# A change to a kernel

A Trainium2 kernel in Tile. Each change is traced through the code before it is run; then its result is given, and at the end why.

## The inputs

From the reference program:

~~~python
D_MODEL = 1024
BATCH = 1
SEQ = 512
DEPTH = 2
WINDOWS = (128, 512, 2048)
DILATIONS = (1, 4, 16)
N_GROUPS = 3
HEADS_PER_GROUP = 8
HEAD_DIM = 128
N_ATTN_HEADS = N_GROUPS * HEADS_PER_GROUP
ATTN_OUT_WIDTH = HEADS_PER_GROUP * HEAD_DIM
QKV_WIDTH = N_GROUPS * 3 * HEADS_PER_GROUP * HEAD_DIM
NUM_BUCKETS = 32
MAX_DISTANCE = 2048
LRU_WIDTH = D_MODEL
LRU_BLOCKS = 4
LRU_BLOCK_WIDTH = LRU_WIDTH // LRU_BLOCKS
LRU_CONV_WIDTH = 4
LRU_C = 8.0
D_FF = 3 * D_MODEL
FFN_CONV_WIDTH = 3
RMS_EPS = 1e-6
NEG_INF = -1e30
N_ATTN_LAYERS = (DEPTH + 1) // 2
N_LRU_LAYERS = DEPTH // 2
kernel_name = "hybrid_dilated_attn_rglru_convffn"
_drawn_inputs = setup_inputs
def setup_inputs(seed: int = 0) -> dict:
    key = jax.random.key(seed)
    ks = jax.random.split(key, 32)
    f32 = jnp.float32
    nrm = lambda k, shape, s: jax.random.normal(k, shape, f32) * s
    gain = lambda k: 1.0 + 0.05 * jax.random.normal(k, (DEPTH, D_MODEL), f32)
    a_target = jax.random.uniform(ks[20], (N_LRU_LAYERS, LRU_WIDTH), f32, 0.9, 0.999)
    p = a_target ** (1.0 / LRU_C)
    lam = jnp.log(p) - jnp.log1p(-p)
    return {
        "x": nrm(ks[0], (BATCH, SEQ, D_MODEL), 1.0),
        "norm_mix_pre": gain(ks[1]),
        "norm_mix_post": gain(ks[2]),
        "norm_ffn_pre": gain(ks[3]),
        "norm_ffn_post": gain(ks[4]),
        "rel_bias": nrm(ks[5], (NUM_BUCKETS, N_ATTN_HEADS), 0.5),
        "attn_w_qkv": nrm(ks[6], (N_ATTN_LAYERS, D_MODEL, QKV_WIDTH), D_MODEL ** -0.5),
        "attn_w_o": nrm(ks[7], (N_ATTN_LAYERS, ATTN_OUT_WIDTH, D_MODEL), ATTN_OUT_WIDTH ** -0.5),
        "lru_w_in": nrm(ks[8], (N_LRU_LAYERS, D_MODEL, 2 * LRU_WIDTH), D_MODEL ** -0.5),
        "lru_conv_w": nrm(ks[9], (N_LRU_LAYERS, LRU_CONV_WIDTH, LRU_WIDTH), LRU_CONV_WIDTH ** -0.5),
        "lru_conv_b": nrm(ks[10], (N_LRU_LAYERS, LRU_WIDTH), 0.02),
        "lru_ga_w": nrm(ks[11], (N_LRU_LAYERS, LRU_BLOCKS, LRU_BLOCK_WIDTH, LRU_BLOCK_WIDTH), LRU_BLOCK_WIDTH ** -0.5),
        "lru_ga_b": nrm(ks[12], (N_LRU_LAYERS, LRU_BLOCKS, LRU_BLOCK_WIDTH), 0.02),
        "lru_gx_w": nrm(ks[13], (N_LRU_LAYERS, LRU_BLOCKS, LRU_BLOCK_WIDTH, LRU_BLOCK_WIDTH), LRU_BLOCK_WIDTH ** -0.5),
        "lru_gx_b": nrm(ks[14], (N_LRU_LAYERS, LRU_BLOCKS, LRU_BLOCK_WIDTH), 0.02),
        "lru_lambda": lam,
        "lru_w_out": nrm(ks[15], (N_LRU_LAYERS, LRU_WIDTH, D_MODEL), LRU_WIDTH ** -0.5),
        "ffn_w_up": nrm(ks[16], (DEPTH, D_MODEL, 2 * D_FF), D_MODEL ** -0.5),
        "ffn_conv_w": nrm(ks[17], (DEPTH, FFN_CONV_WIDTH, 2 * D_FF), FFN_CONV_WIDTH ** -0.5),
        "ffn_conv_b": nrm(ks[18], (DEPTH, 2 * D_FF), 0.02),
        "ffn_w_down": nrm(ks[19], (DEPTH, D_FF, D_MODEL), D_FF ** -0.5),
    }
def setup_inputs(seed=0):
    import zlib
    import numpy as np
    out = dict(_drawn_inputs(seed))
    spreads = {}
    factors = {'lru_ga_b': 28.589, 'lru_gx_b': 8.0}
    for name, (base, spread) in spreads.items():
        noise = np.random.default_rng([zlib.crc32(name.encode()), seed]).standard_normal(out[name].shape)
        drawn = base * np.exp(spread * noise) if base else spread * noise
        out[name] = __import__('jax').numpy.asarray(drawn.astype(out[name].dtype))
    for name, factor in factors.items():
        out[name] = (out[name] * factor).astype(out[name].dtype)
    return out
~~~

## The kernel

This version passes the check below. Parts that the changes do not touch are left out, as marked.

~~~python
import math
from contextlib import ExitStack
import numpy as np
import concourse.bass as bass
import concourse.tile as tile
from concourse import mybir
from concourse.masks import make_identity
from concourse._compat import with_exitstack
F32 = mybir.dt.float32
F32R = mybir.dt.float32r
I32 = mybir.dt.int32
AF = mybir.ActivationFunctionType
ALU = mybir.AluOpType
AX = mybir.AxisListType
P = 128
S = 512
D = 1024
KD = D // P
HEADS = 8
HD = 128
D_FF = 3 * D
EPS = 1e-6
NEG = -1e30
BUCKETS = 32
MAX_DISTANCE = 2048
SCALE = HD**-0.5
TOE = 384
W_UNITS = 8
RAW_BUFS = 2
SLOTS = {"gate": 1, "pair": 2}
ADDED = ("first", "sum", "first1", "sum1", "mix")
PIECES = {"first": 0, "first1": 0, "gate": 1}
GEN_BUFS = 29
TOE_BUFS = 3
CP_PAD = 8
WARM = 14
PAIRS = [([0, 1], False), ([2, 3], True), ([4, 5], True), ([6, 7], False), ([8, 9], False), ([10, 11], False)]
DOWN_FROM = 6
DOWN_UNITS = 2
DOWN_AT = (3, 5, 6, 7, 8, 9, 12, 13, 15, 16, 17, 18, 19, 22)
WIDE_STEPS = (1, 3, 1, 2)
TOKEN_PACE = (1, 1, 1, 1, 1, 1, 1, 1)
SHORT_ORDER = [
    ([0, 1], [0, 1, 2]), ([0], [3]), ([2, 3], [0]), ([1], [3]), ([2, 3], [1]), ([2], [2, 3]), ([3], [2, 3]),
]
LAST_ORDER = [
    ([0, 1], [0, 1, 2]), ([2], [0]), ([0], [3]), ([1], [3]), ([3], [0]), ([2, 3], [1]), ([2], [2, 3]), ([3], [2, 3]),
]
VALUE_STEPS = [("l", 1, 1), ("l", 2, 0), ("l", 2, 1), ("l", 3, 0), ("l", 3, 1), ("s", 0, 0)]
VALUE_STEPS += [("s", 0, 2), ("s", 0, 3), ("s", 1, 0), ("s", 1, 1), ("s", 1, 2), ("s", 1, 3)]
def _bucket(dist):
    max_exact = BUCKETS // 2
    d = np.maximum(dist, 1).astype(np.float64)
    large = max_exact + (
        np.log(d / max_exact) / np.log(MAX_DISTANCE / max_exact) * (BUCKETS - max_exact)
    ).astype(np.int32)
    large = np.minimum(large, BUCKETS - 1)
    return np.where(dist < max_exact, dist, large).astype(np.int32)
# ... lines 59 to 107 left out
):
    nc = tc.nc
    ctx.enter_context(tc.manual_schedule())
    cp = ctx.enter_context(tc.tile_pool(name="cp", bufs=1))
    twice = cp.tile([P, CP_PAD], F32, tag="pad", name="pad")
    htp = ctx.enter_context(tc.tile_pool(name="htp", bufs=1))
    wp = ctx.enter_context(tc.tile_pool(name="wp", bufs=W_UNITS))
    gp = ctx.enter_context(tc.tile_pool(name="gp", bufs=GEN_BUFS))
    sp = ctx.enter_context(tc.tile_pool(name="sp", bufs=8))
    pp = ctx.enter_context(tc.tile_pool(name="pp", bufs=8, space=bass.MemoryType.PSUM))
    dp = ctx.enter_context(tc.tile_pool(name="dp", bufs=1, space=bass.MemoryType.DRAM))
    uid = [0]
    def nm(s):
        uid[0] += 1
        return f"{s}{uid[0]}"
    def gen(dt=F32, s="g"):
        return gp.tile([P, 512], dt, tag="g", name=nm(s))
    def psum(s="ps"):
        return pp.tile([P, 512], F32, tag="ps", name=nm(s))
    def small(cols, s="s"):
        return sp.tile([P, cols], F32, tag=f"s{cols}", name=nm(s))
    mm = nc.tensor.matmul
    ident = cp.tile([P, P], F32, tag="ident", name="ident")
    make_identity(nc, ident)
    xs_sb = []
    def load_x(t, cuts=1, src=None):
        xt = htp.tile([P, D], F32, tag="x", name=nm("x"), bufs=8)
        n = D // cuts
        for i in range(cuts):
            c = slice(i * n, (i + 1) * n)
            nc.sync.dma_start(xt[:, c], (x[0, t * P : (t + 1) * P, :] if src is None else src)[:, c])
        return xt
    def gains(*srcs, eng=nc.gpsimd):
        g = cp.tile([P, 2, D], F32, tag="gain", name=nm("gain"))
        for i, (src, layer) in enumerate(srcs):
            row = src[layer]
            eng.dma_start(g[:, i, :], bass.AP(tensor=row.tensor, offset=row.offset, ap=[[0, P], [1, D]]))
        return [g[:, i, :] for i in range(2)]
    def split(hi, lo, raw):
        nc.scalar.activation(hi, raw, AF.Copy)
        nc.vector.tensor_tensor(lo, raw, hi.bitcast(F32), op=ALU.subtract)
    plan, splits = [], []
    state = {"raw": 0, "free": RAW_BUFS, "at": 0, "live": 0, "next": 0, "rows": False, "hold": False, "slots": 4}
    raws, units, late = {}, {}, []
    sides, first_tiles = [], []
    total = {"open": True, "tile": None, "cols": 0, "next": 0}
    finished, after, todo = set(), {}, {}
    def add(kind, kd, cols, srcs, behind=None, own=True):
        n = len(plan)
        plan.append((kind, kd, cols, srcs))
        todo[n] = 0
        if kind in ADDED:
            after[n] = behind
        if own:
            for j in range(PIECES.get(kind, 2)):
                split_next(n, j)
        return n
    def split_next(i, j):
        splits.append((i, j))
        todo[i] += 1
# ... lines 168 to 170 left out
        if kind in ("halves", "last"):
# ... lines 172 to 178 left out
        if kind in SLOTS:
# ... lines 180 to 184 left out
    def pump(limit=2, now=False):
        for _ in range(limit):
            i, j = splits[state["at"]] if state["at"] < len(splits) else (None, 0)
            if i in raws and state["live"] < W_UNITS:
# ... lines 189 to 192 left out
                hi, lo = (
                    wp.tile([P] + list(raw.shape[1:]), F32R, tag=t, name=nm("w" + t)) for t in ("hi", "lo")
# ... lines 195 to 211 left out
    def low_parts():
        for i, j, lo, raw, hi in late:
            nc.vector.tensor_tensor(lo, raw, hi.bitcast(F32), op=ALU.subtract)
            done_reading(i, j)
        late.clear()
    def done_reading(i, j):
        finished.add((i, j))
        todo[i] -= 1
        if todo[i]:
            return
        kind = plan[i][0]
        if kind in SLOTS:
            state["slots"] += SLOTS[kind]
        elif kind not in ADDED:
            state["free"] += 1
# ... lines 227 to 243 left out
    def add_up(i):
        kind, kd, cols, srcs = plan[i]
        if total["tile"] is None or total["cols"] != cols:
            total["cols"] = cols
            total["tile"] = cp.tile([P, 512 // cols, 4, cols], F32, tag="gain", name=nm("sum"))
# ... lines 249 to 259 left out
    def load():
        i = state["raw"]
        kind, kd, cols, srcs = plan[i]
        if kind in SLOTS:
            n = SLOTS[kind]
            raw = [htp.tile([P, kd // n, cols], F32, tag="x", name=nm("raw"), bufs=8) for _ in range(n)]
            state["slots"] -= n
        else:
            raw = wp.tile([P, kd, cols], F32, tag="raw", name=nm("raw"), bufs=RAW_BUFS)
# ... lines 269 to 286 left out
    def chunk():
        i = state["next"]
        state["next"] += 1
        return i
    def take(i, j):
        while (i, j) not in units:
            before = state["live"]
            pump(1, True)
            if before == state["live"]:
                low_parts()
                loads()
                pump(1, True)
            assert before != state["live"], (i, j, plan[i][0], state, splits[state["at"]], total["open"])
        if any((i, j) == key[:2] for key in late):
            low_parts()
        return units[i, j]
    def done(n=1):
        state["live"] -= n
    def side(steps, delay=1, late=False):
        sides.append([delay, steps, late])
    def tick():
        run_sides(False)
        if not state["hold"]:
            pump(1 if state["live"] >= W_UNITS - 2 else 2)
        if state["rows"]:
            low_parts()
            loads()
        run_sides(True)
    def run_sides(late):
        for s in list(sides):
            if s[2] != late:
                continue
            s[0] -= 1
            if s[0] <= 0:
                try:
                    s[0] = next(s[1])
                except StopIteration:
                    sides.remove(s)
    def drain():
        while sides:
            tick()
    def corner_of(w, i, c0):
        return w[i * 512 : i * 512 + 512, c0 : c0 + 256].rearrange("(k p) c -> p k c", p=P)
    def w_cols(w, c0, kind="feat", own=True):
        return add(kind, KD, 256, [(w[:, c0 : c0 + 256].rearrange("(k p) c -> p k c", p=P), KD)], own=own)
    def w_value(w, *cuts):
        for i in range(2):
            w_quarter("value", w, i, cuts)
    def w_quarter(kind, w, i, cuts, behind=None):
        rows = w[i * 512 : (i + 1) * 512, :]
        srcs = [(rows[:, c0 : c0 + n].rearrange("(k p) c -> p k c", p=P), n) for c0, n in cuts]
        return add(kind, 4, 512, srcs, behind)
    def w_rows(w, r0, kind="rows"):
        add(kind, 2, D, [(w[r0 : r0 + 256, :].rearrange("(k p) c -> p k c", p=P), 2)])
# ... lines 341 to 355 left out
        before.update(mix=(mix, 0), sum=(more, 0))
    PASSES = [(0, 0), (0, 1), (1, 0)]
    def mm3(dst, l, r, start, stop):
        for n, (a, b) in enumerate(PASSES):
            mm(dst, l[a], r[b], start=start and n == 0, stop=stop and n == 2)
    def rms(parts, before=None, after=None):
        ss, b, v, y, q = small(2), small(1), small(1), small(1), small(1)
        for i, h in enumerate(parts):
# ... lines 364 to 377 left out
    def root_table():
        one = small(1)
        nc.scalar.activation(one, ident[:, 0:1], AF.Sqrt)
    def halves(ap):
        return [ap[:, 0:512], ap[:, 512:1024]]
    def new_hT():
        return tuple(htp.tile([P, KD, S], F32R, tag=f"hT{i}", name=nm(f"hT{i}")) for i in range(2))
    def prenorm(t, hT, g, wait):
        xh, gh = halves(xs_sb[t]), halves(g)
        xs = [gen(s="xs") for _ in range(2)]
        def gained(i):
            nc.vector.tensor_tensor(xs[i], xh[i], gh[i], op=ALU.mult)
        y, q = rms(xh, lambda: gained(0), lambda: gained(1))
        for i in range(2):
            nc.vector.tensor_scalar(xs[i], xs[i], y, q, op0=ALU.mult, op1=ALU.mult)
        yield wait
        transposed(t, xs, hT)
    def transposed(t, xs, hT, parts=(0, 1)):
        for i in parts:
            ps = psum("tr")
            for k in range(4):
                nc.tensor.transpose(ps[:, k * P : (k + 1) * P], xs[i][:, k * P : (k + 1) * P], ident)
            ps3 = ps.rearrange("p (k c) -> p k c", k=4)
            hi = hT[0][:, 4 * i : 4 * i + 4, t * P : (t + 1) * P]
            lo = hT[1][:, 4 * i : 4 * i + 4, t * P : (t + 1) * P]
            nc.scalar.activation(hi, ps3, AF.Copy)
            nc.vector.tensor_tensor(lo, ps3, hi.bitcast(F32), op=ALU.subtract)
    def first_norm(tiles, g):
        n = len(tiles)
        ss, b, v, y, q = (small(2)[:, :n] for _ in range(5))
# ... lines 408 to 435 left out
        yield xs
    def postnorm(t, banks, g, final):
        xh, gh = halves(xs_sb[t]), halves(g)
        u = [gen(s="post") for _ in range(2)]
        def gained(i):
            nc.vector.tensor_tensor(u[i], banks[i], gh[i], op=ALU.mult)
        y, q = rms(banks, lambda: gained(0), lambda: gained(1))
        nc.vector.tensor_tensor(y, y, q, op=ALU.mult)
        for i in range(2):
            nc.vector.scalar_tensor_tensor(xh[i], u[i], y, xh[i], op0=ALU.mult, op1=ALU.add)
            if final:
                nc.sync.dma_start(out[0, t * P : (t + 1) * P, i * 512 : (i + 1) * 512], xh[i])
    def norms(t, banks, post_g, pre_g, hT, spill, extra):
        state["hold"] = t >= 2
        if extra:
# ... lines 451 to 461 left out
    def feat(W, hT, dst, n0, n1):
        for k in range(KD):
            mm3(
                dst[:, n0:n1],
                [w[:, k, :] for w in W],
                [h[:, k, n0:n1] for h in hT],
                k == 0,
                k == KD - 1,
            )
    def corner(hT, i, j):
        return lambda a: hT[a][:, 4 * i : 4 * i + 4, j * 256 : (j + 1) * 256]
    def token_sums(hT):
# ... lines 474 to 480 left out
        def make(pace):
            pace = iter(pace)
            prior, rest = None, []
            for name in (3, 2, 4, 1):
                hi, lo = (htp.tile([P, 4, 256], F32R, tag="x", name=nm("T"), bufs=8) for _ in range(2))
                made[name] = hi, lo
                parts = [(corner(hT, *ij)(x).bitcast(F32), sg) for ij, sg in terms_of[name] for x in range(2)]
                if name in (3, 1):
                    first = parts.pop(0)[0]
                    prior = [first[:, 2 * h : 2 * h + 2] for h in range(2)]
                r = [gen(s="run").rearrange("p (k c) -> p k c", k=2) for _ in range(2)]
                for h in range(2):
                    k = slice(2 * h, 2 * h + 2)
                    a = prior[h]
                    for b, sg in parts:
                        nc.vector.tensor_tensor(r[h], a, b[:, k], op=ALU.add if sg > 0 else ALU.subtract)
                        a = r[h]
                    nc.scalar.activation(hi[:, k], r[h], AF.Copy)
                    for f in rest:
                        f()
                    rest = [
                        lambda k=k, a=a, hi=hi, lo=lo: nc.vector.tensor_tensor(
                            lo[:, k], a, hi[:, k].bitcast(F32), op=ALU.subtract
                        )
                    ]
                    yield next(pace)
                prior = r
            rest[0]()
        return (lambda name: lambda a: made[name][a]), make
    def product(banks, act):
        i = chunk()
        while plan[i][0] == "first":
            i = chunk()
        for j in range(2):
            W = take(i, j)
            for u in range(2):
                for k in range(2):
                    for n, (a, b) in enumerate(PASSES):
                        mm(
                            banks[u],
                            act(a)[:, 2 * j + k, u * P : (u + 1) * P],
                            W[b][:, k, :],
                            start=(j, k, n) == (0, 0, 0),
                            stop=(j, k, n) == (1, 1, 2),
                        )
            done()
    def two(s="vq"):
        return [psum(s) for _ in range(2)]
    def each(dst, a, b, op):
        for u in range(2):
            nc.vector.tensor_tensor(dst[u], a[u], b[u], op=op)
    def feat_tiles(n, hT, sink, halves=False, between=None, at=None):
        if halves:
            ids = [chunk() for _ in range(n)]
            W = {}
            banks = [psum() for _ in range(2 * n)]
            for hf in range(2):
                for j in range(2 * n):
                    if not hf:
                        W[j] = take(ids[j // 2], j % 2)
                    feat(W[j], hT, banks[j], hf * 256, hf * 256 + 256)
                    if hf:
                        done()
                        sink(j, banks[j])
                    tick()
            return
        for c in range(n):
            i = chunk() if at is None else at
            for m in range(2):
                ps = psum()
                feat(take(i, m), hT, ps, 0, S)
                done()
                sink(2 * c + m, ps)
                tick()
                if between:
                    between()
    def rows_proj(nchunks, act, order, post, pre, spill=None, extra=None, begin=None):
        A = {}
        seq = []
        for _, cs in order:
            seq += [k for c in cs for k in (2 * c, 2 * c + 1) if k not in seq]
        def prep(n):
            for k in seq[:n]:
                a = None if k in A else act(k)
                if a:
                    A[k] = a
        def run():
            return rows_run(nchunks, A, prep, seq, order, post, pre, spill, extra, begin)
        return prep, run
    def rows_run(nchunks, A, prep, seq, order, post, pre, spill, extra, begin):
        total.update(open=False, tile=None)
        post_g, pre_g = gains(*[g for g in (post, pre) if g is not None])
        if begin:
            begin()
        hT = new_hT() if pre is not None else None
        W, banks = {}, {}
# ... lines 577 to 580 left out
        for tiles, chunks in order:
# ... lines 582 to 615 left out
    def act_split(srcs):
        def f(k):
            if isinstance(srcs, dict) and k not in srcs:
                return None
            hi, lo = gen(F32R, "ahi"), gen(F32R, "alo")
            split(hi, lo, srcs[k])
            return hi, lo
        return f
    def column_rows(parts):
        n = sum(c for _, c in parts)
        st = gen(s="st")
        at = 0
        for src, c in parts:
            nc.sync.dma_start(st[at : at + c, :P], src)
            at += c
        return st, n
    def columns(st, n):
        ps = psum("cols")
        nc.tensor.transpose(ps[:, :n], st[:n, :P], ident[:n, :n])
        res = cp.tile([P, n], F32, tag=f"cols{n}", name=nm("cols"), bufs=4 if n == 96 else 1)
        nc.vector.tensor_copy(res, ps[:, :n])
        return res
    ffn_cols, lru_cols = {}, []
    def feature_rows():
        v = lambda r: r.rearrange("(j p) -> j p", p=P)
        v2 = lambda r: r.rearrange("n (j p) -> (n j) p", p=P)
        yield column_rows(
            [(v(lru_conv_w[0, k]), 8) for k in range(4)]
            + [(v(lru_conv_b[0]), 8), (v2(lru_ga_b[0]), 8), (v2(lru_gx_b[0]), 8), (v(lru_lambda[0]), 8)]
        )
        for layer in range(2):
            cw, cb = ffn_conv_w[layer], ffn_conv_b[layer]
            yield column_rows([(v(cw[0]), 48), (v(cw[1]), 48)])
            yield column_rows([(v(cw[2]), 48), (v(cb), 48)])
    def feature_columns(rows):
# ... lines 651 to 653 left out
        c8 = cp.tile([P, 8], F32, tag="c8", name="c8")
# ... lines 655 to 673 left out
    def ffn(layer, hT, post, pre, spill):
        ca, cc = ffn_cols[layer]
        def conv(ps, j):
            u = gen(s="u")
            nc.scalar.activation(
                u, ps, AF.Identity, scale=cc[:, j : j + 1], bias=cc[:, 48 + j : 49 + j]
            )
            for d, wc in ((1, ca[:, 48 + j : 49 + j]), (2, ca[:, j : j + 1])):
                nc.vector.scalar_tensor_tensor(
                    u[:, d:], ps[:, : S - d], wc, u[:, d:], op0=ALU.mult, op1=ALU.add
                )
            return u
        gv = {}
        def gated(b, ps, k):
            u = conv(ps, k if b < 2 else 24 + k)
            if b < 2:
                nc.scalar.activation(u, u, AF.Gelu_apprx_tanh)
            if k in gv:
                nc.vector.tensor_tensor(gv[k], gv[k], u, op=ALU.mult)
            else:
                gv[k] = u
        state["slots"] -= 4
        total_of, make = token_sums(hT)
        def sevenths(j, n):
            outs = {}
            def product(piece, act, *then):
                W = take(*piece)
                q = psum("vq")
                for n in range(2):
                    for k in range(4):
                        mm3(
                            q[:, n * 256 : (n + 1) * 256],
                            [w[:, k, n * P : (n + 1) * P] for w in W],
                            [act(a)[:, k, :] for a in range(2)],
                            k == 0,
                            k == 3,
                        )
                done()
                return q
            def out(p, s, a, q, op):
                if p not in outs:
                    outs[p] = [gen(s="w") for _ in range(2)]
                for n in range(2):
                    c = slice(n * 256, (n + 1) * 256)
                    nc.vector.tensor_tensor(outs[p][n][:, s * 256 : (s + 1) * 256], a[:, c], q[:, c], op=op)
# ... lines 719 to 743 left out
            def ends():
                for p in range(2):
                    for n in range(2):
                        gated(0, outs[p][n], 2 * (j + p) + n)
                        yield 2
            side(ends())
        def operands(base):
            def piece(i, j):
                return [gv[base + 4 * i + k][:, j * 256 : (j + 1) * 256] for k in range(4)]
            def slot(dt=F32R):
                return htp.tile([P, 4, 256], dt, tag="x", name=nm("A"), bufs=8)
# ... lines 755 to 783 left out
        def begin_operand(ops):
            op = next(ops, None)
            if op:
                next(op)
                waiting.append(op)
        def end_operand():
            if waiting:
                ready.append(next(waiting.pop(0)))
        def write():
            for dst, src in written:
                nc.sync.dma_start(dst, src)
            written.clear()
        def down_units():
            ops = (op for n in range(DOWN_UNITS) for op in operands(8 * n))
            for _ in range(2):
                begin_operand(ops)
                end_operand()
                yield
            for n in range(DOWN_UNITS):
                yield from down_unit(n, ops)
            write()
        def down_unit(unit, ops):
            c, y = [gen(s="c") for _ in range(2)], [gen(s="y") for _ in range(2)]
            def step(combine):
                op = ready.pop(0)
                q = two()
                product(q, lambda a: op[a])
                begin_operand(ops)
                write()
                combine(q)
                end_operand()
            def out(p, s, tiles):
                for u in range(2):
                    t = 2 * s + u
                    if unit < DOWN_UNITS - 1:
                        written.append((downs[unit][place(t, p)], tiles[u]))
                    else:
                        parts[t, p] = tiles[u]
            def p1(q):
                for u in range(2):
                    nc.scalar.activation(c[u], q[u], AF.Copy)
            def p2(q):
                each(y, c, q, ALU.add)
            def p3(q):
                o = [gen(s="o") for _ in range(2)]
                each(o, c, q, ALU.add)
                out(0, 0, o)
            def p4(q):
                each(y, q, y, ALU.subtract)
                each(c, q, c, ALU.subtract)
            def p5(q):
                o = [gen(s="o") for _ in range(2)]
                each(o, y, q, ALU.subtract)
                out(1, 0, o)
            def p6(q):
                each(c, q, c, ALU.subtract)
            def p7(q):
                each(y, y, q, ALU.add)
                each(c, c, q, ALU.subtract)
                out(1, 1, y)
                out(0, 1, c)
# ... lines 845 to 847 left out
        downs = [dp.tile([S, D], F32, name=nm("down")) for _ in range(DOWN_UNITS - 1)]
        parts = {}
        def place(t, p):
            return slice(t * P, (t + 1) * P), slice(p * 512, (p + 1) * 512)
        def gather():
            for t in range(4):
                for p in range(2):
                    for d in downs:
                        nc.gpsimd.dma_start(parts[t, p], d[place(t, p)], accum_op=ALU.add)
        def extra(t):
            return [parts[t, p] for p in range(2)]
# ... lines 859 to 884 left out
                def sink(b, ps):
                    gated(2 if wide else b, ps, 2 * j + b % 2)
# ... lines 887 to 894 left out
    def attention(hT, post, pre, spill):
        e_sb = gen(s="e")
        back = cp.tile([P, P], F32, tag="back", name="back")
        res2 = cp.tile([P, 8], F32, tag="res", name="res")
        res, block = res2[:, 0:4], res2[:, 4:8]
        rowv = [dp.tile([8, TOE], F32, name=f"rowv{g}") for g in range(3)]
        skew = [dp.tile([8, P, TOE], F32, name=f"skew{g}") for g in range(3)]
        def biases():
            rb = cp.tile([BUCKETS + 1, 24], F32, tag="rb", name="rb")
# ... lines 904 to 925 left out
            yield 1
            yield from feature_columns(rows)
        tables = [(0, h, 256) for h in range(HEADS)]
        tables += [(g, h, P) for h in range(6) for g in (1, 2)] + [(g, h, P) for g in (1, 2) for h in (6, 7)]
        asked = []
        def toeplitz(*which):
            while tables and len(asked) < TOE_BUFS:
                g, h, n = tables.pop(0)
                T = gp.tile([P, 256], F32, tag="toe", name=nm("toe"), bufs=TOE_BUFS)
                o = skew[g].offset + h * P * TOE + 127
                src = bass.AP(tensor=skew[g].tensor, offset=o, ap=[[TOE - 1, P], [1, n]])
                nc.gpsimd.dma_start(T[:, :n], src)
                asked.append(((g, h), T))
            key, T = asked.pop(0)
            assert key == which
            return T
        vrows = {}
        st0 = cp.tile([P, 4, 2, 8], F32, tag="st0", name="st0")
        o0 = []
        def qk(ps, scale, permute):
            o = gen(s="qk")
            dst = o.rearrange("p (r u) -> p r u", r=4) if permute else o
            src = ps.rearrange("p (u r) -> p r u", r=4) if permute else ps
            if scale is not None:
                nc.scalar.activation(dst, src, AF.Copy, scale=scale)
            else:
                nc.vector.tensor_copy(dst, src)
            return o
        def values(vs):
            ids = [chunk(), chunk()]
            banks = {}
            begin = first_tiles[0] if first_tiles else None
            for t in range(4):
                if begin and t < 2:
                    begin(t)
                banks[t] = psum("v")
                for u in range(4):
                    W = take(ids[u // 2], u % 2)
                    steps = [(k, a, b) for k in (2 * u, 2 * u + 1) for a, b in PASSES]
                    if begin and t == 0:
                        steps.sort(key=lambda s: PASSES.index(s[1:]))
                    for k, a, b in steps:
                        mm(
                            banks[t],
                            hT[a][:, k, t * P : (t + 1) * P],
                            W[b][:, k % 2, :],
                            start=(k, a, b) == (0, 0, 0),
                            stop=(k, a, b) == (KD - 1, 1, 0),
                        )
                    if t == 3 and u % 2:
                        done(2)
                if begin and t == 0:
                    continue
                if begin and t == 1:
                    begin(2)
                for u in (0, 1) if begin and t == 1 else (t,):
                    o = gen(s="v")
                    nc.scalar.activation(o, banks[u], AF.Copy)
                    vs.append(o)
                tick()
        def value_steps(p0):
            vds = [dp.tile([S, 512], F32, name=f"vrows{p0 + i}") for i in range(2)]
            vrows.update({p0: vds[0], p0 + 1: vds[1]})
            def out(p, s, tiles):
                for u in range(2):
                    t = 2 * s + u
                    nc.sync.dma_start(vds[p][t * P : (t + 1) * P, :], tiles[u])
            def steps():
                q = two()
                c = [gen(s="c") for _ in range(2)]
                product(q, corner(hT, 0, 0))
                for u in range(2):
                    nc.scalar.activation(c[u], q[u], AF.Copy)
                q = two()
                product(q, corner(hT, 1, 0))
                o = [gen(s="v") for _ in range(2)]
                each(o, c, q, ALU.add)
                out(0, 0, o)
                yield
                q = two()
                y = [gen(s="y") for _ in range(2)]
                product(q, total_of(3))
                each(y, c, q, ALU.add)
                yield
                q = two()
                product(q, total_of(2))
                each(y, q, y, ALU.subtract)
                each(c, q, c, ALU.subtract)
                yield
                q = two()
                product(q, corner(hT, 1, 1))
                each(c, q, c, ALU.subtract)
                yield
                q = two()
                product(q, total_of(4))
                o = [gen(s="v") for _ in range(2)]
                each(o, y, q, ALU.subtract)
                out(1, 0, o)
                yield
                q = two()
                product(q, total_of(1))
                each(y, y, q, ALU.add)
                each(c, c, q, ALU.subtract)
                out(1, 1, y)
                out(0, 1, c)
                yield
            return steps()
        def by_residue(vd, vs):
            for r in range(4):
                o = gen(s="vp")
                nc.sync.dma_start(o, vd.rearrange("(u r) c -> r u c", r=4)[r])
                vs.append(o)
        def qk_sink(q, k, permute):
            def f(b, ps):
                (q if b % 4 < 2 else k).append(qk(ps, SCALE if b % 4 < 2 else None, permute))
            return f
        def vtile(vs, t, part):
            return vs[t][:, part * P : (part + 1) * P]
        def scores(dst, ps, bias, mx):
            nc.vector.tensor_tensor_reduce(
                dst, ps, bias, scale=1.0, scalar=3 * NEG, op0=ALU.add, op1=ALU.max, accum_out=mx
            )
        def local(h, hh, q, k, v):
            T = toeplitz(0, h)
            L = [gen(s="L") for _ in range(2)]
            Sp = [psum("S") for _ in range(2)]
            mx = small(4)
            for a in range(4):
                o = (a % 2) * 256
                lo, k0 = (P, 0) if a == 0 else (0, (a - 1) * P)
                mm(Sp[a // 2][:, o + lo : o + 256], q[hh][:, a * P : (a + 1) * P], k[hh][:, k0 : (a + 1) * P],
                   start=True, stop=True)
            for a in range(4):
                o = (a % 2) * 256
# ... lines 1060 to 1072 left out
            for c in range(2):
                grp = blocks[4 * c : 4 * c + 4]
                ps = psum("PT")
                for n, (a, j) in enumerate(grp):
                    o = (a % 2) * 256 + j * P
                    nc.tensor.transpose(ps[:, n * P : (n + 1) * P], L[a // 2][:, o : o + P], ident)
                pt = gen(s="PT")
                if c:
                    nc.scalar.activation(pt[:, : len(grp) * P], ps[:, : len(grp) * P], AF.Copy)
                else:
                    nc.vector.tensor_copy(pt, ps)
                for n, b in enumerate(grp):
                    pts[b] = pt[:, n * P : (n + 1) * P]
            yield 1
            po = psum("O")
            for a in range(4):
                js = [1] if a == 0 else [0, 1]
                for j in js:
                    mm(po[:, a * P : (a + 1) * P], pts[a, j], vtile(v, a - 1 + j, h % 4), start=j == js[0], stop=j == 1)
            o = gen(s="o0")
            nc.scalar.activation(o, po, AF.Copy)
            od = dp.tile([P, 512], F32, name=f"o0d{h}")
            nc.sync.dma_start(od, o)
            o0.append(od)
        def strided(h, hh, qks, v, ahead=None):
            st1 = st1_box[0]
# ... lines 1099 to 1102 left out
            def exps(L, neg, gi):
                for r in range(4):
                    c = slice(r * P, (r + 1) * P)
                    nc.scalar.activation(
                        L[:, c], L[:, c], AF.Exp, bias=neg[:, r : r + 1],
                        accum_out=s12[:, 4 * gi + r : 4 * gi + r + 1],
                    )
            for gi in range(2):
                q, k = qks[gi]
                T = toeplitz(gi + 1, h)
                ps = psum("S")
                for r in range(4):
                    c = slice(r * P, (r + 1) * P)
                    mm(ps[:, c], q[hh][:, c], k[hh][:, c], start=True, stop=True)
                L = gen(s="L")
                for r in range(4):
# ... lines 1119 to 1180 left out
            for r in range(4):
                c = slice(r * P, (r + 1) * P)
                for gi in range(2):
                    mm(po[:, c], vtile(v, r, 2 * gi + hh), pts[gi][:, c], start=gi == 0, stop=gi == 1)
            pt0 = psum("OT")
            for a in range(4):
                c = slice(a * P, (a + 1) * P)
                nc.tensor.transpose(pt0[:, c], ow[:, c], ident)
            o = gen(s="oT")
            nc.scalar.activation(o.rearrange("p (u r) -> p r u", r=4), po.rearrange("p (r u) -> p r u", r=4), AF.Copy)
            nc.vector.tensor_tensor(o, o, pt0, op=ALU.add)
            oT[h] = o
        st1_box, oT = [], {}
        def regroup():
# ... lines 1195 to 1201 left out
            yield 1
            pst = psum("st")
            for a in range(4):
                mm(pst[:, :64], e_sb[:, a * P : (a + 1) * P], sel[:, a * 64 : (a + 1) * 64], start=a == 0, stop=a == 3)
            st1 = cp.tile([P, 2, 8, 4], F32, tag="st1", name="st1")
            nc.vector.tensor_copy(st1.rearrange("p s h r -> p (s h r)"), pst[:, :64])
            st1_box.append(st1)
        total_of, make = token_sums(hT)
        build = biases()
        next(build)
        def one(g):
            yield next(g)
        def value_all():
            side(make([1] * 8), late=True)
            yield
            yield from value_steps(0)
            yield from value_steps(2)
        steps = value_all()
        def step(*at):
            if at in VALUE_STEPS:
                next(steps, None)
                tick()
        for hp in range(4):
            q, k = [], []
            if hp % 2 == 0:
                v = []
                values(v)
            if hp == 0:
                first_tiles.clear()
                side(build)
            if hp == 1:
                next(steps)
            sink = qk_sink(q, k, False)
            for j in range(2):
                feat_tiles(1, hT, lambda m, ps: sink(2 * j + m, ps))
                step("l", hp, j)
            for hh in range(2):
                side(local(2 * hp + hh, hh, q, k, v), 1 + hh)
        side(regroup(), 4)
        prep, run = rows_proj(4, act_split(oT), LAST_ORDER, post, pre, spill)
        for hp in range(4):
            qs, ks, v = [], [], []
            last = hp == 3
            sink = qk_sink(qs, ks, True)
            heads = []
            for j in range(4):
                if j == 3:
                    by_residue(vrows[hp], v)
                if j == 1 and last:
                    prep(2)
                if j == 2 and last:
                    both = [(qs[:2], ks[:2])]
                    heads = [strided(6 + hh, hh, both, v, True) for hh in range(2)]
                    for hh, g in enumerate(heads):
                        side(one(g), 1 + hh)
                feat_tiles(1, hT, lambda m, ps: sink(2 * j + m, ps))
                step("s", hp, j)
            if last:
                both.append((qs[2:], ks[2:]))
                for hh, g in enumerate(heads):
                    next(g)
                    side(g, 1 + hh)
                prep(4)
                for t in range(4):
                    xs_sb[t] = load_x(t)
            else:
                both = [(qs[2 * g : 2 * g + 2], ks[2 * g : 2 * g + 2]) for g in range(2)]
                for hh in range(2):
                    side(strided(2 * hp + hh, hh, both, v), 1 + hh)
        return run()
    def lru(hT, post, pre, spill):
        cl, c8 = lru_cols
        xb, xs = [], []
        def conv(ps, j):
            u = gen(s="xb")
            nc.scalar.activation(u, ps, AF.Identity, scale=cl[:, 24 + j : 25 + j], bias=cl[:, 32 + j : 33 + j])
            for d in (1, 2, 3):
                wc = cl[:, (3 - d) * 8 + j : (3 - d) * 8 + j + 1]
                nc.vector.scalar_tensor_tensor(
                    u[:, d:], ps[:, : S - d], wc, u[:, d:], op0=ALU.mult, op1=ALU.add
                )
            hi, lo = gen(F32R, "xhi"), gen(F32R, "xlo")
            split(hi, lo, u)
            xb.append(u)
            xs.append((hi, lo))
        hs, rs, gb = [], {}, []
        def gates(n):
            W = take(chunk(), 0)
# ... lines 1290 to 1307 left out
        def decay(ns):
# ... lines 1309 to 1324 left out
            for j in js:
                a, th, _ = at[j]
                nc.vector.tensor_tensor(th, th, xb[j], op=ALU.mult)
                nc.vector.tensor_tensor_scan(th, a, th, 0.0, op0=ALU.mult, op1=ALU.add)
                hs.append(th)
                gate(j)
        def gate(j):
            if j < len(hs) and j < len(gb):
                nc.vector.tensor_tensor(hs[j], hs[j], gb[j], op=ALU.mult)
        def gate_out(j2):
            def f(m, ps):
                u = gen(s="gb")
                nc.scalar.activation(u, ps, AF.Gelu_apprx_tanh)
                gb.append(u)
                gate(len(gb) - 1)
            feat_tiles(1, hT, f)
        feat_tiles(2, hT, lambda j, ps: conv(ps, j), True)
        feat_tiles(1, hT, lambda m, ps: conv(ps, 4 + m))
        gates(0)
        feat_tiles(1, hT, lambda m, ps: conv(ps, 6 + m))
        for n in (1, 2, 3):
            gates(n)
# ... lines 1347 to 1350 left out
        prep(4)
        decay((2, 3))
        gate_out(2)
        gate_out(3)
        return run()
    qkv, w_in = attn_w_qkv[0], lru_w_in[0]
    def quarters(p0):
        def q(kind, i, f):
            return kind, qkv, i, [(g * 3 * D + 2 * D + (p0 + f) * 256, 256) for g in (1, 2)]
        return [
            [q("value", 0, 0), q("value", 1, 0)],
            [q("first", 0, 0), q("sum", 0, 1)],
            [q("sum", 1, 1)],
            [q("sum", 1, 0)],
            [q("value", 1, 1)],
            [q("first", 0, 1), q("sum", 1, 1)],
        ]
    parts = iter(quarters(0) + quarters(2))
    finished.add(None)
    chain = [None]
    def value_part(*at):
        if at in VALUE_STEPS:
            for q in next(parts):
                n = w_quarter(*q, behind=chain[-1])
                if q[0] == "sum":
                    chain.append((n, 1))
    def down_quarters(layer, ends):
        for n in range(DOWN_UNITS):
            w = ffn_w_down[layer][n * D : (n + 1) * D, :]
            def q(kind, i, f, behind=None):
                return w_quarter(kind, w, i, [(f * 512, 512)], behind)
            q("value", 0, 0)
            yield
            q("first", 0, 0, ends["sum"])
            one = q("sum", 0, 1)
            yield
            q("value", 1, 0)
            yield
            more = q("sum", 1, 1, (one, 1))
            yield
            q("value", 1, 1)
            yield
            all_ = q("sum", 1, 0, (more, 1))
            yield
            q("first", 0, 1, (all_, 1))
            ends["sum"] = (q("sum", 1, 1), 1)
            yield
    for hp in range(4):
        if hp % 2 == 0:
            w_value(qkv, (2 * D + hp * 256, 512))
        for j in range(2):
            w_cols(qkv, j * D + hp * 256)
            value_part("l", hp, j)
    for hp in range(4):
        for c, (g, j) in enumerate(((1, 0), (1, 1), (2, 0), (2, 1))):
            w_cols(qkv, g * 3 * D + j * D + hp * 256)
            value_part("s", hp, c)
    for c in range(4):
        w_rows(attn_w_o[0], c * 256)
    for layer in range(2):
# ... lines 1411 to 1421 left out
        for js, wide in PAIRS:
            if not wide:
                for j in js:
                    for c0 in (0, D_FF):
                        n = w_cols(w_up, c0 + j * 256, own=False)
                        for m in range(2):
                            split_next(n, m)
# ... lines 1429 to 1437 left out
    def warm_up():
        one, ps = gen(F32R, "one"), psum("warm")
        nc.vector.memset(one.bitcast(F32), 1.0)
        for _ in range(WARM):
            mm(ps, one[:, :P], one, start=True, stop=True)
    hT = new_hT()
# ... lines 1444 to 1472 left out
    spills = [[dp.tile([P, D], F32, name=f"xd{i}{t}") for t in range(4)] for i in range(2)]
    hT = attention(hT, (norm_mix_post, 0), (norm_ffn_pre, 0), spills[0])
    hT = ffn(0, hT, (norm_ffn_post, 0), (norm_mix_pre, 1), spills[0])
    hT = lru(hT, (norm_mix_post, 1), (norm_ffn_pre, 1), spills[1])
    ffn(1, hT, (norm_ffn_post, 1), None, spills[1])
    drain()
_INS = [
# ... lines 1480 to 1483 left out
def kernel(**inputs):
# ... lines 1485 to 1492 left out
    for name, value in [(n, inputs[n]) for n in _INS] + list(consts.items()):
        a = _np.ascontiguousarray(value)
        arrays[f"in_{name}_dram"] = a
        args.append(nc.dram_tensor(f"in_{name}_dram", a.shape, _mybir.dt.from_np(a.dtype), kind="ExternalInput").ap())
    args.append(nc.dram_tensor("out_0_dram", (1, S, D), _mybir.dt.float32, kind="ExternalOutput").ap())
# ... lines 1498 to 1502 left out
~~~

## The check

Each version is built for the chip and then run in the instruction-level simulator with its race detector on. The run must end, and the outputs must be finite and agree with the reference within bounds. A version can fail by a data race, a semaphore race, a deadlock, NaN or inf, wrong values, a read of memory that it has not written, or a refusal by the build. The simulator fills memory that was never written with NaN and refuses most reads of bytes that still belong to an earlier tile. Tile gives a tile its slot at its first write; tiles of one tag take their slots in the order in which the code first writes them, while other ready work may be reordered; a deadlock over slots is found when the kernel is built.

## Change 1, to the kernel above

~~~diff
--- before.py
+++ after.py
@@ -46,8 +46,9 @@
 LAST_ORDER = [
     ([0, 1], [0, 1, 2]), ([2], [0]), ([0], [3]), ([1], [3]), ([3], [0]), ([2, 3], [1]), ([2], [2, 3]), ([3], [2, 3]),
 ]
-VALUE_STEPS = [("l", 1, 1), ("l", 2, 0), ("l", 2, 1), ("l", 3, 0), ("l", 3, 1), ("s", 0, 0)]
-VALUE_STEPS += [("s", 0, 2), ("s", 0, 3), ("s", 1, 0), ("s", 1, 1), ("s", 1, 2), ("s", 1, 3)]
+LOCAL_STEPS = [("l", 0, 0), ("l", 0, 1), ("l", 1, 0), ("l", 1, 1), ("l", 2, 0)]
+VALUE_STEPS = LOCAL_STEPS + [("l", 2, 1), ("l", 3, 0), ("l", 3, 1), ("s", 0, 0), ("s", 0, 1), ("s", 0, 2)]
+VALUE_STEPS += [("s", 1, 0), ("s", 1, 1), ("s", 1, 2), ("s", 1, 3), ("s", 2, 0), ("s", 2, 1)]
 def _bucket(dist):
     max_exact = BUCKETS // 2
     d = np.maximum(dist, 1).astype(np.float64)
@@ -951,46 +952,45 @@
             else:
                 nc.vector.tensor_copy(dst, src)
             return o
-        def values(vs):
+        def first_values():
             ids = [chunk(), chunk()]
-            banks = {}
-            begin = first_tiles[0] if first_tiles else None
-            for t in range(4):
-                if begin and t < 2:
-                    begin(t)
-                banks[t] = psum("v")
+            begin = first_tiles.pop()
+            q = [two("v"), two("v")]
+            for t in range(2):
+                begin(t)
                 for u in range(4):
                     W = take(ids[u // 2], u % 2)
                     steps = [(k, a, b) for k in (2 * u, 2 * u + 1) for a, b in PASSES]
-                    if begin and t == 0:
+                    if t == 0:
                         steps.sort(key=lambda s: PASSES.index(s[1:]))
                     for k, a, b in steps:
                         mm(
-                            banks[t],
+                            q[k // 4][t],
                             hT[a][:, k, t * P : (t + 1) * P],
                             W[b][:, k % 2, :],
-                            start=(k, a, b) == (0, 0, 0),
-                            stop=(k, a, b) == (KD - 1, 1, 0),
+                            start=(k % 4, a, b) == (0, 0, 0),
+                            stop=(k % 4, a, b) == (3, 1, 0),
                         )
-                    if t == 3 and u % 2:
+                    if t and u % 2:
                         done(2)
-                if begin and t == 0:
-                    continue
-                if begin and t == 1:
-                    begin(2)
-                for u in (0, 1) if begin and t == 1 else (t,):
-                    o = gen(s="v")
-                    nc.scalar.activation(o, banks[u], AF.Copy)
-                    vs.append(o)
-                tick()
-        def value_steps(p0):
+            begin(2)
+            c = [gen(s="c") for _ in range(2)]
+            for u in range(2):
+                nc.scalar.activation(c[u], q[0][u], AF.Copy)
+            o = [gen(s="v") for _ in range(2)]
+            each(o, c, q[1], ALU.add)
+            tick()
+            return c, o
+        def to_rows(p0):
             vds = [dp.tile([S, 512], F32, name=f"vrows{p0 + i}") for i in range(2)]
             vrows.update({p0: vds[0], p0 + 1: vds[1]})
             def out(p, s, tiles):
                 for u in range(2):
                     t = 2 * s + u
                     nc.sync.dma_start(vds[p][t * P : (t + 1) * P, :], tiles[u])
-            def steps():
+            return out
+        def value_steps(out, c=None):
+            if not c:
                 q = two()
                 c = [gen(s="c") for _ in range(2)]
                 product(q, corner(hT, 0, 0))
@@ -1002,34 +1002,33 @@
                 each(o, c, q, ALU.add)
                 out(0, 0, o)
                 yield
-                q = two()
-                y = [gen(s="y") for _ in range(2)]
-                product(q, total_of(3))
-                each(y, c, q, ALU.add)
-                yield
-                q = two()
-                product(q, total_of(2))
-                each(y, q, y, ALU.subtract)
-                each(c, q, c, ALU.subtract)
-                yield
-                q = two()
-                product(q, corner(hT, 1, 1))
-                each(c, q, c, ALU.subtract)
-                yield
-                q = two()
-                product(q, total_of(4))
-                o = [gen(s="v") for _ in range(2)]
-                each(o, y, q, ALU.subtract)
-                out(1, 0, o)
-                yield
-                q = two()
-                product(q, total_of(1))
-                each(y, y, q, ALU.add)
-                each(c, c, q, ALU.subtract)
-                out(1, 1, y)
-                out(0, 1, c)
-                yield
-            return steps()
+            q = two()
+            y = [gen(s="y") for _ in range(2)]
+            product(q, total_of(3))
+            each(y, c, q, ALU.add)
+            yield
+            q = two()
+            product(q, total_of(2))
+            each(y, q, y, ALU.subtract)
+            each(c, q, c, ALU.subtract)
+            yield
+            q = two()
+            product(q, corner(hT, 1, 1))
+            each(c, q, c, ALU.subtract)
+            yield
+            q = two()
+            product(q, total_of(4))
+            o = [gen(s="v") for _ in range(2)]
+            each(o, y, q, ALU.subtract)
+            out(1, 0, o)
+            yield
+            q = two()
+            product(q, total_of(1))
+            each(y, y, q, ALU.add)
+            each(c, c, q, ALU.subtract)
+            out(1, 1, y)
+            out(0, 1, c)
+            yield
         def by_residue(vd, vs):
             for r in range(4):
                 o = gen(s="vp")
@@ -1084,6 +1083,8 @@
                 for n, b in enumerate(grp):
                     pts[b] = pt[:, n * P : (n + 1) * P]
             yield 1
+            while len(v) < 4:
+                yield 1
             po = psum("O")
             for a in range(4):
                 js = [1] if a == 0 else [0, 1]
@@ -1211,26 +1212,26 @@
         next(build)
         def one(g):
             yield next(g)
-        def value_all():
-            side(make([1] * 8), late=True)
-            yield
-            yield from value_steps(0)
-            yield from value_steps(2)
-        steps = value_all()
+        local_v = [[], []]
+        def to_local(p, s, tiles):
+            local_v[p].extend(tiles)
+        def value_all(c):
+            yield from value_steps(to_local, c)
+            yield from value_steps(to_rows(0))
+            yield from value_steps(to_rows(2))
         def step(*at):
             if at in VALUE_STEPS:
                 next(steps, None)
                 tick()
         for hp in range(4):
             q, k = [], []
-            if hp % 2 == 0:
-                v = []
-                values(v)
             if hp == 0:
-                first_tiles.clear()
+                c, o = first_values()
+                to_local(0, 0, o)
+                steps = value_all(c)
+                side(make([1] * 8), late=True)
                 side(build)
-            if hp == 1:
-                next(steps)
+            v = local_v[hp // 2]
             sink = qk_sink(q, k, False)
             for j in range(2):
                 feat_tiles(1, hT, lambda m, ps: sink(2 * j + m, ps))
@@ -1245,7 +1246,7 @@
             sink = qk_sink(qs, ks, True)
             heads = []
             for j in range(4):
-                if j == 3:
+                if j == 3 and hp:
                     by_residue(vrows[hp], v)
                 if j == 1 and last:
                     prep(2)
@@ -1256,6 +1257,8 @@
                         side(one(g), 1 + hh)
                 feat_tiles(1, hT, lambda m, ps: sink(2 * j + m, ps))
                 step("s", hp, j)
+            if not hp:
+                by_residue(vrows[hp], v)
             if last:
                 both.append((qs[2:], ks[2:]))
                 for hh, g in enumerate(heads):
@@ -1354,18 +1357,20 @@
         gate_out(3)
         return run()
     qkv, w_in = attn_w_qkv[0], lru_w_in[0]
-    def quarters(p0):
+    def quarters(cuts, begun=False):
         def q(kind, i, f):
-            return kind, qkv, i, [(g * 3 * D + 2 * D + (p0 + f) * 256, 256) for g in (1, 2)]
-        return [
-            [q("value", 0, 0), q("value", 1, 0)],
+            return kind, qkv, i, cuts(f)
+        return [[q("value", 0, 0), q("value", 1, 0)]] * (not begun) + [
             [q("first", 0, 0), q("sum", 0, 1)],
             [q("sum", 1, 1)],
             [q("sum", 1, 0)],
             [q("value", 1, 1)],
             [q("first", 0, 1), q("sum", 1, 1)],
         ]
-    parts = iter(quarters(0) + quarters(2))
+    def strided_cuts(p0):
+        return lambda f: [(g * 3 * D + 2 * D + (p0 + f) * 256, 256) for g in (1, 2)]
+    parts = quarters(lambda f: [(2 * D + f * 512, 512)], True)
+    parts = iter(parts + quarters(strided_cuts(0)) + quarters(strided_cuts(2)))
     finished.add(None)
     chain = [None]
     def value_part(*at):
@@ -1396,8 +1401,8 @@
             ends["sum"] = (q("sum", 1, 1), 1)
             yield
     for hp in range(4):
-        if hp % 2 == 0:
-            w_value(qkv, (2 * D + hp * 256, 512))
+        if hp == 0:
+            w_value(qkv, (2 * D, 512))
         for j in range(2):
             w_cols(qkv, j * D + hp * 256)
             value_part("l", hp, j)
~~~

### Trace

1. The hunks in order.
   - Constants: `LOCAL_STEPS` adds 5 steps, and `VALUE_STEPS` grows to 5 + 6 + 6 = 17 entries.
   - `values` becomes `first_values`: four PSUM `v` banks instead of one per token tile, with `c` and `o` from tag `g`.
   - `value_steps` is split into `to_rows` and a generator that can skip its first stage when `c` is given.
   - `local` gets `while len(v) < 4: yield 1` before `po`.
   - `value_all`: lists `local_v`, tiles kept in SBUF through `to_local`, and `side(make([1] * 8), late=True)` moved to hp 0.
   - `by_residue` for hp 0 moves to after the j loop.
   - `quarters` takes `cuts` and `begun`, and its sequence starts with the local weights. The second `w_value` is dropped.

2. Do the banks of `first_values` accumulate correctly? `q[k // 4][t]` takes k 0 to 3 in `q[0]` and k 4 to 7 in `q[1]`. For t=1, `start` holds at k=0 and k=4 with pass (0,0), and `stop` at k=3 and k=7 with pass (1,0). For t=0 the sort by pass is within each u. At u=0 the first matmul is (0,0,0), then (1,0,0), then pass (0,1), and so on. At u=2 the first is (4,0,0), whose start holds in its own bank. Each group has its own 2 KiB bank, so no start clears another group's bits. The sum `o = c + q[1]` has one PSUM input. This closes.

3. Does the order of weights match? Plan: 0 and 1 value, 2 feat, 3 first, 4 sum(0,1), 5 feat, 6 sum(1,1), 7 feat, 8 sum(1,0), 9 feat, 10 value(1,1), 11 feat, 12 first, 13 sum. Consumption: `ids` takes 0 and 1, feat takes 2, and `product` skips 3 through `while plan[i][0] == "first"` and takes 4. Feat takes 5, then 6, 7, 8, 9, 10 and 11, and the fifth product skips 12 and takes 13. The pairing T3/sum01, T2/sum11, corner/sum10, T4/value11, T1/last sum is that of the old generator. The 17 steps match the 5 + 6 + 6 entries of `parts`. This closes.

4. Are the local value tiles in token order? `to_local(0, 0, o)` gives tokens 0 and 1. Stage T4 calls `out(1, 0, o)`. Stage T1 calls `out(1, 1, y)` and then `out(0, 1, c)`. Both lists therefore end as t = 0, 1, 2, 3. `vtile(v, a - 1 + j, h % 4)` indexes a 512-column tile of four heads, which agrees with cuts `2 * D + f * 512`. The list is filled at `("l", 2, 0)`, and `len(v) < 4` holds heads 0 and 1 until then. This closes.

5. Is `vrows` complete before `by_residue`? The pair p0=0 ends at `("s", 0, 2)`. hp 0 reads after its j loop and hp 1 at its j=3. The pair p0=2 ends at `("s", 2, 1)`, and hp 2 reads at j=3. The DRAM writes come first in the code. This closes.

6. Are the token sums ready when `product(q, total_of(3))` is traced? The old code ran `next(steps)` at hp 1 and first used T3 at `("l", 1, 1)`, after two `feat_tiles(1, ...)` calls, which is four ticks. Now `side(make([1] * 8), late=True)` is registered after the tick inside `first_values`, and the first use is `step("l", 0, 0)`, after one `feat_tiles(1, ...)`. That loop is `for m in range(2)` with one `tick()` each, so there are two ticks. `step` runs `next(steps, None)` before its own `tick()`.

7. `make` run by hand. The side has delay 1 and every pace value is 1, so each tick advances it by one.
   - Tick 1, name 3, h=0: `r[0]` is formed and `hi[:, 0:2]` is written. `rest` is empty, then `rest` becomes the lambda for `lo[:, 0:2]`. Yield.
   - Tick 2, name 3, h=1: `r[1]` is formed and `hi[:, 2:4]` is written. `for f in rest: f()` writes `lo[:, 0:2]`. `rest` becomes the lambda for `lo[:, 2:4]`. Yield.
   - Tick 3 would start name 2 and only then issue `lo[:, 2:4]`.

   Two ticks have run, so `lo[:, 2:4]` of T3 has no traced writer.

8. Does the product read that part? `act(a)[:, 2 * j + k, u * P : (u + 1) * P]` with `PASSES` entry (1, 0) takes `made[3][1]`, the `lo` tile. For j=0 it reads k = 0 and 1, which are written. For j=1 it reads indices 2 and 3. No tick lies between the j iterations. `take` can call `pump`, `low_parts` and `loads`, but the deferred lambda sits in the local `rest` of `make`, and only the next advance of that generator can run it. `low_parts` walks `late`, a different list. So the matmuls on `lo[:, 2]` and `lo[:, 3]` come before the write in program order, and dependency tracking makes the later write wait for the read, not the reverse.

9. What do those bytes hold? `lo` is a tile of tag `x` whose slot was given at the write of `lo[:, 0:2]`. Its second half is 2 × 256 × 4 = 2048 bytes per partition, which this tile has not written. They are either never written or bytes of an earlier tile in that slot. Both are refused reads. The seed of the product is certain on every schedule, because nothing else writes the range.

10. Are later stages affected? `step("l", 0, 0)` ticks once and the next feat twice, so make has done 5 steps before T2 is used. T2 occupies steps 3 and 4, and its last lo is flushed at step 5. T4 and T1 come later still. Only T3 is caught.

11. Can the `gain` slot lock up? Plan entry 3 is now an added kind, and `add_up` allocates tag `gain`, which the first norm's gains also use with one slot. Whether it runs before the last gain read depends on `loads`, `pump` and `first_norm`, partly left out. It stays open and is not decided.

12. Tag `g` pressure at `("l", 2, 0)`: two waiting heads hold 2 `pt` tiles each (4), then `c`, `y` and `v` tiles (8), `e_sb` (1), q and k of the current pair (up to 4), plus some L tiles. That is not shown to exceed 29, with parts of `local` left out.

13. Weighing. The read in step 8 is met at the first value step and is certain. The slot questions of steps 11 and 12 are only possible. NaN in the values would be a consequence of the same read. The forecast is that the version fails on a read of the unwritten second half of T3's `lo` tile.

Verdict before the run: it reads memory that it has not written, or goes out of bounds (chance of passing: 4 in 100).

### Result

The version read memory that it had not written, or went out of bounds.

~~~text
RuntimeError: Attempt to read data for sbuf tensor T92_415 (id: 88) accessed memory that's uninitialized
~~~

## Trying a fix

Steps 7 and 8 of the trace found this fault. Sum tile `T92_415` is likely T3's `lo`: two ticks leave its last lambda in `rest` when `product(q, total_of(3))` reads it. A third tick is needed, so `make` must be registered before the tick that ends `first_values`.

~~~diff
--- before.py
+++ after.py
@@ -980,5 +980,4 @@
             o = [gen(s="v") for _ in range(2)]
             each(o, c, q[1], ALU.add)
-            tick()
             return c, o
         def to_rows(p0):
@@ -1231,4 +1230,5 @@
                 steps = value_all(c)
                 side(make([1] * 8), late=True)
+                tick()
                 side(build)
             v = local_v[hp // 2]
~~~

The moved tick runs `make` once and `feat_tiles` twice more; the third advance writes `lo[:, 2:4]` of T3 before `step("l", 0, 0)`. Total ticks and the start of `build` stay the same. The sums read `hT` one tick sooner, but after `begin(2)` and that tick's ordinary sides. T2 and later sums gain a tick. The built version had no slot deadlock; earlier first writes in tags `x` and `g`, or a second hidden fault, remain the smaller risk. Chance of passing: 85 in 100.

The patched version passed the check.

The run confirms that a third advance before `step("l", 0, 0)` cures the fault; the patched version was not run on a chip. It keeps all of the change, but leaves no advance spare. The first cause's "must be registered before the tick" is too strong: `make` could also write the pending `lo` before yielding. The forecast that the sums read a finished `hT` rests partly on the left-out lines of `start`.

## Why change 1 failed

The rule that decides the case is in the code and the message: the read must follow the write in traced order, because Tile makes a later write wait for an earlier read.

A chip would be harmed: the code lets the matmul take whatever bytes lie in that slot, and these enter the values.

The trace in hindsight. Steps 7 and 8, with step 6's count of two ticks in the new code, decided it.

Step 6 is false in "first used T3 at `("l", 1, 1)`, after two `feat_tiles(1, ...)` calls, which is four ticks". That stage used `corner(hT, 0, 0)` and `corner(hT, 1, 0)`. T3 came at `("l", 2, 0)`, after 4 + 1 + 4 + 2 = 11 ticks.

Step 9 left two cases open, and the message settles it as uninitialized.

The doubts of steps 11 and 12 rested on left-out lines. The patched version keeps the added kind at plan entry 3 and the heads that wait until `("l", 2, 0)`, and it builds and passes.

To carry over. When a change moves a consumer nearer to a generator that writes its last part one advance late, count the advances before the first read, including whether the step ticks before or after it consumes.
